# A change to a kernel

A Trainium2 kernel in Tile. Each change is traced through the code before it is run; then its result is given, and at the end why.

## The inputs

From the reference program:

~~~python
D_MODEL = 1024
BATCH = 1
SEQ = 512
DEPTH = 2
GRID_W = 64
N_MIXERS = 2
NA_HEADS = 16
NA_HEAD_DIM = D_MODEL // NA_HEADS
NA_ROWS_MAX = 8
NA_KW = 16
NA_QB = 16
NA_KC = NA_QB + NA_KW
NEG_INF = -1e30
RW_HEAD = 64
RW_HEADS = D_MODEL // RW_HEAD
RW_DECAY_LORA = max(32, int(round(1.8 * D_MODEL ** 0.5 / 32)) * 32)
RW_ICLR_LORA = max(32, int(round(1.8 * D_MODEL ** 0.5 / 32)) * 32)
RW_GATE_LORA = max(32, int(round(0.6 * D_MODEL ** 0.8 / 32)) * 32)
RW_GN_EPS = 64e-5
D_FF = 2816
LN_EPS = 1e-5
DN_ALPHA = (2 * DEPTH) ** 0.25
DN_BETA = (8 * DEPTH) ** -0.25
kernel_name = "hybrid_natten_rwkv7_macaron_deepnorm"
_drawn_inputs = setup_inputs
def setup_inputs(seed: int = 0) -> dict:
    key = jax.random.key(seed)
    ks = iter(jax.random.split(key, 32))
    D, F = D_MODEL, D_FF
    n_a = (DEPTH + 1) // 2
    n_b = DEPTH // 2
    nrm = lambda shape, s: jax.random.normal(next(ks), shape, jnp.float32) * s
    return {
        'x': nrm((BATCH, SEQ, D), 1.0),
        'ffn_w_in': nrm((DEPTH, 2, D, 2 * F), D ** -0.5),
        'ffn_w_out': nrm((DEPTH, 2, F, D), F ** -0.5 * DN_BETA),
        'ln_g': 1.0 + nrm((DEPTH, 3, D), 0.02),
        'ln_b': nrm((DEPTH, 3, D), 0.02),
        'na_w_qkv': nrm((n_a, D, 3 * D), D ** -0.5),
        'na_b_qkv': nrm((n_a, 3 * D), 0.02),
        'na_rpb': nrm((n_a, NA_HEADS, 2 * NA_ROWS_MAX - 1, 2 * NA_KW - 1), 0.02),
        'na_w_o': nrm((n_a, D, D), D ** -0.5 * DN_BETA),
        'na_b_o': nrm((n_a, D), 0.02),
        'rw_mix': jax.random.uniform(next(ks), (n_b, 6, D), jnp.float32),
        'rw_w_rkv': nrm((n_b, 3, D, D), D ** -0.5),
        'rw_w0': jax.random.uniform(next(ks), (n_b, 2, D), jnp.float32, -6.0, 0.0),
        'rw_w1': nrm((n_b, 2, D, RW_DECAY_LORA), D ** -0.5),
        'rw_w2': nrm((n_b, 2, RW_DECAY_LORA, D), 0.5 * RW_DECAY_LORA ** -0.5),
        'rw_a0': nrm((n_b, 2, D), 0.1),
        'rw_a1': nrm((n_b, 2, D, RW_ICLR_LORA), D ** -0.5),
        'rw_a2': nrm((n_b, 2, RW_ICLR_LORA, D), 0.5 * RW_ICLR_LORA ** -0.5),
        'rw_g1': nrm((n_b, D, RW_GATE_LORA), D ** -0.5),
        'rw_g2': nrm((n_b, RW_GATE_LORA, D), RW_GATE_LORA ** -0.5),
        'rw_k_k': 0.85 + nrm((n_b, D), 0.02),
        'rw_k_a': 1.0 + nrm((n_b, D), 0.02),
        'rw_r_k': nrm((n_b, RW_HEADS, RW_HEAD), 0.1),
        'rw_lnx_g': 1.0 + nrm((n_b, D), 0.02),
        'rw_lnx_b': nrm((n_b, D), 0.02),
        'rw_w_out': nrm((n_b, D, D), D ** -0.5 * DN_BETA),
    }
def setup_inputs(seed=0):
    import zlib
    import numpy as np
    out = dict(_drawn_inputs(seed))
    spreads = {}
    factors = {'na_b_qkv': 6.971,
     'na_rpb': 33.338,
     'na_b_o': 3.519,
     'rw_w1': 8.0,
     'rw_w2': 8.0,
     'rw_a0': 7.185,
     'rw_k_k': 64.0,
     'rw_k_a': 8.0,
     'rw_lnx_g': 28.653,
     'rw_lnx_b': 27.211}
    for name, (base, spread) in spreads.items():
        noise = np.random.default_rng([zlib.crc32(name.encode()), seed]).standard_normal(out[name].shape)
        drawn = base * np.exp(spread * noise) if base else spread * noise
        out[name] = __import__('jax').numpy.asarray(drawn.astype(out[name].dtype))
    for name, factor in factors.items():
        out[name] = (out[name] * factor).astype(out[name].dtype)
    return out
~~~

## The kernel

This version passes the check below. Parts that the changes do not touch are left out, as marked.

~~~python
# ... lines 1 to 3 stand in the diff
import concourse.bass as bass
import concourse.tile as tile
from concourse import mybir
from concourse.masks import make_identity
F32 = mybir.dt.float32
BF16 = mybir.dt.bfloat16
F32R = mybir.dt.float32r
I32 = mybir.dt.int32
AF = mybir.ActivationFunctionType
ALU = mybir.AluOpType
AX = mybir.AxisListType
P = 128
D = 1024
S = 512
FF = 2816
NF = FF // P
ND = D // P
NT = S // P
ROWS = 8
GW = 64
QB = 16
KW = 16
NB = GW // QB
HEADS = 16
HD = 64
# ... lines 29 to 31 left out
C_LNG, C_LNB, C_BQ, C_BK = 0, 6, 12, 13
C_MIX, C_A0, C_KK, C_KA, C_RK, C_XG, C_XB = 14, 20, 22, 23, 24, 25, 26
C_A0H, C_NKK, C_KKH, C_KA1, C_KA2 = 27, 29, 30, 31, 32
NCOLS, NCOLS_ALL = 27, 33
CH = 64
NC = S // CH
NU = 2 * NC
# ... lines 39 to 44 stand in the diff
HALF = (A, B)
def chunks(ap):
    return ap.rearrange("p (c t) -> p c t", t=CH)
def halves_of(ap):
    return ap.rearrange("p (h t) -> p h t", h=2)
def flat2(ap):
    return ap[:, :D], ap[:, D:]
def flat(ap):
    return ap.rearrange("p a b -> p (a b)")
class Trunk:
    def __init__(self, ctx, tc):
        self.tc = tc
        self.nc = tc.nc
        nc = self.nc
        self.const = ctx.enter_context(tc.tile_pool(name="const", bufs=1))
        self.ident = self.const.tile([P, P], F32, name="ident")
        make_identity(nc, self.ident)
        self.eps = self.const.tile([P, 1], F32, name="eps")
        nc.gpsimd.memset(self.eps, LN_EPS)
    @contextmanager
    def activations(self):
        with self.pool("sb") as self.sb:
            yield
# ... lines 68 to 82 left out
        for dst, src, n, mul, add in ((C_A0H, C_A0, 2, 0.5, 0.0), (C_NKK, C_KK, 1, -1.0, 0.0), (C_KKH, C_KK, 1, 0.5, 0.0),
                                      (C_KA1, C_KA, 1, 0.5, 0.0), (C_KA2, C_KA, 1, -0.5, 1.0)):
            nc.vector.tensor_scalar(self.cols[:, dst : dst + n, :], self.cols[:, src : src + n, :], mul, add, ALU.mult, ALU.add)
    def col(self, i, c):
        return self.cols[:, i, c : c + 1]
# ... lines 88 to 93 left out
    def weights(self, n, raw=2):
# ... lines 95 to 99 left out
    def bank(self, tag="bank"):
        return self.ps.tile([P, 512], F32, name=tag, tag=tag, bufs=self.banks.get(tag))
    def load_unit(self, src, chunks=None, ring=False):
        rows = P if chunks else src.shape[0]
        raw = self.raw()
        u = self.ring() if ring else self.sb_w.tile([P, 2 * D], F32R, name="w", tag="w", bufs=self.nw)
        u = u.rearrange("p (i f) -> p i f", i=2)
        dst = raw[:rows] if chunks is None else raw.rearrange("p (c f) -> p c f", c=chunks)
# ... lines 108 to 111 left out
        return self.sb_w.tile([P, 1024], F32, name="raw", tag="raw", bufs=self.nraw)
# ... lines 113 to 116 left out
        for _ in range(3):
# ... lines 118 to 120 left out
    def tmp(self):
        return self.sb.tile([P, S], F32, name="tmp", tag="tmp", bufs=4)
    def load_cols(self, w, c0, ring=False):
        return self.load_unit(w[:, c0 : c0 + P].rearrange("(c p) f -> p c f", p=P), ND, ring)
    def load_rows(self, w, r0, c0=0, ring=False):
        return self.load_unit(w[r0 : r0 + P, c0 : c0 + D], None, ring)
    def split(self, h, l, raw, eng=None):
        self.nc.scalar.activation(h, raw, AF.Copy)
        (eng or self.nc.vector).tensor_tensor(l, raw, h.bitcast(F32), ALU.subtract)
    def mm3(self, out, wh, wl, xh, xl, start, stop):
        nc = self.nc
        nc.tensor.matmul(out, wh, xh, start=start, stop=False)
        nc.tensor.matmul(out, wh, xl, start=False, stop=False)
        nc.tensor.matmul(out, wl, xh, start=False, stop=stop)
    def proj(self, u, pp, xT, half=None):
# ... lines 136 to 140 left out
    def proj_cols(self, u, xT):
        return self.proj(u, self.bank(), xT)
    def lead(self, cols, xT):
        us = [self.load_cols(w, c0, True) for w, c0 in cols]
# ... lines 145 to 150 left out
        us, pps, xT = self.led
# ... lines 152 to 162 left out
    def token_major(self, load, lhs, n, done, lag=LEAD, lead=None):
        acc = {(t, h): self.bank() for t in range(NT) for h in range(2)}
        units = {}
# ... lines 166 to 174 left out
        parts = self.lead(*lead) if lead else None
# ... lines 176 to 188 left out
        for q, pt in enumerate(banks):
# ... lines 190 to 192 left out
    def residual_norm(self, params, xT, scale=ALPHA):
# ... lines 194 to 302 left out
    def rwkv_project(self, dram, xraw, w_rkv, w1, w2, a1, g1, g2, heads):
        nc = self.nc
        with self.pool("rwa") as pool:
            k_units = [self.load_rows(w_rkv[1], c * P, ring=True) for c in range(LEAD)]
            quarters = lambda: self.ring(F32).rearrange("p (c s) -> p c s", c=4)
            xx = [q[:, c, :] for q in (quarters(), quarters()) for c in range(4)]
# ... lines 309 to 311 left out
            mixes.append(XT([self.sb.tile([P, D], F32R, name="xm", tag="x", bufs=NT) for _ in range(NT)]
# ... lines 313 to 316 left out
            def mixed(i):
                m = mixes.pop(0)
                mixes.append(m)
                for c in range(ND):
                    if i == 2:
                        (nc.gpsimd if c else nc.vector).tensor_tensor(xx[c], xraw[:, c, 0:S], xraw[:, c, 2 : S + 2], ALU.add)
                        nc.vector.scalar_tensor_tensor(xx[c], xx[c], 0.5, xraw[:, c, 1 : S + 1], ALU.mult, ALU.subtract)
                    raw = self.tmp()
                    nc.vector.scalar_tensor_tensor(raw, xx[c], self.col(C_MIX + i, c),
                                                   xraw[:, c, 1 : S + 1], ALU.mult, ALU.add)
                    self.split(*m.get(c), halves_of(raw))
                return m
            def store(dst, src):
                t = evac()
                nc.scalar.activation(t, src, AF.Copy)
                nc.sync.dma_start(dst, t)
            def rkv(i, m, cs):
                for c in cs:
                    store(dram["rkv"][i][:, c, :], self.proj_cols(self.load_cols(w_rkv[i], c * P), m))
            mk, mw = mixed(2), mixed(1)
            acc = [self.bank() for _ in range(ND)]
            for c in range(ND):
                u = k_units[c] if c < LEAD else self.load_rows(w_rkv[1], c * P)
# ... lines 340 to 346 stand in the diff
                store(dram["rkv"][1][:, o, :], acc[o])
                sq = self.tmp()
                nc.scalar.activation(sq, acc[o], AF.Square, scale=self.col(C_KK, o))
                if o == 0:
                    ss = self.bank()[:HEADS]
                nc.tensor.matmul(ss, heads_t[:, o, :], sq, start=o == 0, stop=o == ND - 1)
            iv = evac()[:HEADS]
# ... lines 354 to 359 stand in the diff
            for z in range(2):
                raw = self.tmp()[: CH + 1]
# ... lines 362 to 369 stand in the diff
                    for h in range(2):
                        pp = self.bank()
                        ws = slice(h * 512, h * 512 + 512)
                        ts = slice(t * P, t * P + P)
                        self.mm3(pp, *(wh[z][: CH + 1, i, ts] for i in range(2)), *(u[: CH + 1, i, ws] for i in range(2)), True, True)
                        th = evac()
# ... lines 376 to 383 stand in the diff
            nc.sync.dma_start(raw, g1[:, P:].rearrange("(c p) f -> p c f", p=P))
            self.split(u2[:, 0], u2[:, 1], raw)
            pg = [self.proj_cols(u, mg), self.bank()]
            for c in range(ND):
                self.mm3(halves_of(pg[1][:32, :]), u2[:, 0, c, :], u2[:, 1, c, :], *mg.get(c), c == 0, c == ND - 1)
            gn = (P, 32)
            for i, n in enumerate(gn):
                raw = self.tmp()[:n]
# ... lines 392 to 399 stand in the diff
                for i, n in enumerate(gn):
# ... lines 401 to 417 stand in the diff
        for c in range(ND):
            raw = self.tmp()
            self.nc.sync.dma_start(raw, o[:, c, :])
            self.split(*oT.get(c), halves_of(raw))
        nxt = self.new_xT()
        self.token_major(
            lambda k, ring: self.load_rows(w_out, k * P, ring=ring),
            oT.tokens, ND,
            self.residual_norm(params, nxt), lead=(lead, nxt))
        return nxt
class Heads:
    kt0 = (0, 64, 192, 256)
    def __init__(self, k, pool, bias):
        self.k, self.nc, self.pool, self.bias = k, k.nc, pool, bias
        self.slots = [k.ring().rearrange("p (i h s) -> p i h s", i=2, h=2) for _ in range(2)]
        self.qk, self.den, self.sc = {}, {}, {}
    def tile(self, name, shape, bufs, dtype=F32):
        return self.pool.tile(shape, dtype, name=name, tag=name, bufs=bufs)
    def queries_keys(self, hp, pps):
        k, nc = self.k, self.nc
        qk = self.qk[hp] = self.slots[hp % 2]
        for i, pp in enumerate(pps):
            col = k.col((C_BQ, C_BK)[i], hp)
            nc.scalar.activation(qk[:, i, 0, :], pp, AF.Identity, bias=col)
            nc.vector.scalar_tensor_tensor(qk[:, i, 1, :], pp, col, qk[:, i, 0, :].bitcast(F32), ALU.add, ALU.subtract)
    def softmax(self, hp, hh):
# ... lines 444 to 447 left out
        bt = k.tmp()[:, : 48 * ROWS]
        nc.sync.dma_start(bt, self.bias[2 * hp + hh])
        nc.scalar.activation(bt, bt, AF.Copy, scale=HD ** 0.5)
# ... lines 451 to 455 left out
        for b in range(NB):
# ... lines 457 to 460 left out
            kk = [qk[rows, 1, i, self.kt0[b] : self.kt0[b] + 256] for i in range(2)]
# ... lines 462 to 468 left out
    def transposes(self, hp, hh):
# ... lines 470 to 473 left out
        self.pt = []
        for b2 in range(2):
            pt = self.tile("pt", [P, 2, 256], 2)
            pb = k.bank()
            for j in range(2):
                for c in range(2):
                    o = (2 * j + c) * P
                    nc.tensor.transpose(pb[:, o : o + P], sc[:, b2 * 2 + j, c * P : (c + 1) * P], k.ident)
            nc.scalar.activation(flat(pt), pb, AF.Copy)
            self.pt.append(pt)
    def values(self, hp, hh):
        nc = self.nc
        hs = slice((2 * hp + hh) * HD, (2 * hp + hh + 1) * HD)
        for b in range(NB):
            for c in range(2):
                nc.tensor.matmul(self.po[:, b * P + hh * 64 : b * P + hh * 64 + 64],
                                 self.pt[b // 2][:, b % 2, c * P : (c + 1) * P], self.v[b][c][:, hs], start=c == 0, stop=c == 1)
    def outputs(self, hp, oT):
        k, nc = self.k, self.nc
        rec = self.tile("rec", [P, NB, 2], 2)
        nc.vector.reciprocal(rec, self.den[hp])
        on = k.tmp().rearrange("p (g d) -> p g d", d=HD)
        nc.vector.tensor_tensor(on, self.po.rearrange("p (g d) -> p g d", d=HD),
                                rec.rearrange("p b (h o) -> p (b h) o", o=1).broadcast_to([P, NB * 2, HD]), ALU.mult)
        pb = k.bank()
        for b in range(NB):
# ... lines 500 to 507 stand in the diff
        self.onesb = pool.tile([P, P], F32, name="onesb")
        self.eye = consts["eye"]
        for n in ("tri", "mask", "onesb"):
            nc.sync.dma_start(getattr(self, n), consts[n])
        raw = self.tile("e", [P, S], 2)
# ... lines 513 to 641 stand in the diff
            c0 = s // 2
            n = 16 - c0
            tm = tile_("tm", [P, 256])
            tv = tm[:, : s * n].rearrange("p (a b) -> p a b", b=n)
# ... lines 646 to 656 stand in the diff
                                         zc[h * 64 + d * 32 : h * 64 + d * 32 + 32, 4 * i : 4 * i + 4], AF.Copy)
        lo, hi = (slice(0, 32), slice(64, 96)), (slice(32, 64), slice(96, 128))
        p1 = k.bank("p").rearrange("p (u t) -> p u t", t=32)
        for h in range(2):
            for u in range(NU):
# ... lines 662 to 735 stand in the diff
        self.s = [t.rearrange("p (i h c s) -> p i h c s", i=2, h=2, c=self.n) for t in tiles]
    def get(self, c, half=None):
        return tuple(self.s[c // self.n][:, i, :, c % self.n] if half is None else self.s[c // self.n][:, i, half, c % self.n]
                     for i in range(2))
    def tokens(self, c, t):
        return tuple(self.s[c // self.n][:, i, t // 2, c % self.n, t % 2 * P : (t % 2 + 1) * P] for i in range(2))
    def put(self, k, q, t, src):
        h, l = (self.s[q][:, j, t // 2, :, t % 2 * P : (t % 2 + 1) * P] for j in range(2))
        k.split(h, l, src.rearrange("p (n t) -> p n t", n=4))
class XRaw:
    def __init__(self, k, pool):
        self.x = pool.tile([P, ND, S + 2], F32, name="xraw")
        k.nc.vector.memset(self.x[:, :, 0:1], 0.0)
        k.nc.vector.memset(self.x[:, :, S + 1 : S + 2], 0.0)
    def put(self, k, q, t, src):
        for n in range(4):
            dst = self.x[:, 4 * q + n, 1 : S + 1].rearrange("p (r c) -> p r c", r=ROWS)[:, :, t * QB : (t + 1) * QB]
            src_n = src[:, n * P : (n + 1) * P].rearrange("p (c r) -> p r c", r=ROWS)
            if q:
                k.nc.vector.tensor_copy(dst, src_n)
            else:
                k.nc.scalar.activation(dst, src_n, AF.Copy)
def trunk_kernel(tc, x, ffn_w_in, ffn_w_out, ln_g, ln_b, cols, w_qkv, b_qkv, bias, mask, w_o, b_o,
                 w_rkv, w1, w2, a1, a2, g1, g2, rw_out, heads, tri, smask, onesb, eye, out):
    nc = tc.nc
    with ExitStack() as ctx:
        k = Trunk(ctx, tc)
        k.ln_g, k.ln_b = ln_g, ln_b
        k.load_cols_params(cols)
# ... lines 765 to 771 stand in the diff
        with k.activations(), k.psum(bank=8), k.weights(3):
            k.load_x(grid(x))
            xT = k.new_xT()
            for t in range(NT):
                k.to_channels(t, k.x[t], xT, (k.bank(), k.bank()))
            list(k.lead(k.ffn_lead(ffn_w_in[0, 0]), xT))
            xT = k.ffn(xT, ffn_w_in[0, 0], ffn_w_out[0, 0], 0, k.new_xT, k.attention_lead(w_qkv))
            xT = k.attention(xT, w_qkv, b_qkv, bias, mask, w_o, b_o, 1, k.ffn_lead(ffn_w_in[0, 1]))
            xT = k.ffn(xT, ffn_w_in[0, 1], ffn_w_out[0, 1], 2, k.new_xT, k.ffn_lead(ffn_w_in[1, 0]))
            with k.pool("xr") as xp:
                xraw = XRaw(k, xp)
                k.ffn(xT, ffn_w_in[1, 0], ffn_w_out[1, 0], 3, lambda: xraw)
# ... lines 784 to 790 stand in the diff
            k.ffn(xT, ffn_w_in[1, 1], ffn_w_out[1, 1], 5, lambda: None)
            k.store_x(rows(out[0]))
def bias_grid(rpb):
    q = np.arange(P)
    m, kr = np.arange(48), np.arange(ROWS)
    dr = np.broadcast_to(kr[None, None, :] - (q % ROWS)[:, None, None] + ROWS - 1, (P, 48, ROWS))
    dc = np.broadcast_to(m[None, :, None] - (q // ROWS)[:, None, None] - 1 + 16, (P, 48, ROWS))
    pad = np.pad(rpb, ((0, 0), (0, 0), (16, 17)))
    return np.ascontiguousarray(pad[:, dr, dc].reshape(HEADS, P, 48 * ROWS))
def window_mask():
# ... lines 801 to 803 left out
    for i, b in enumerate((0, 1, 3)):
        start = np.clip(b * QB + q - KW // 2, 0, GW - KW)[:, None]
        col = np.clip(b * QB - KW // 2, 0, GW - QB - KW) + j[None, :]
        out[:, i] = np.where((col >= start) & (col < start + KW), 0.0, NEG)
    return out
def scan_constants():
    p, t = np.arange(P)[:, None], np.arange(P)[None, :]
    same = p // CH == t // CH
    tri = np.stack([same & (p <= t), same & (p >= t)], 1)
    s, t = p % CH, np.arange(CH)[None, :]
    mask = np.stack([np.stack([s < t, m], 1) for m in (s <= t, s <= CH - 1 - t)], 1)
    eye = np.arange(32)[None, :, None] == 2 * np.arange(16)[None, None, :] + (np.arange(P) % 2)[:, None, None]
    heads = np.arange(HEADS)[None, None, :] == 2 * np.arange(ND)[None, :, None] + (np.arange(P) // CH)[:, None, None]
    f = lambda a: np.ascontiguousarray(a, dtype=np.float32)
    return dict(heads=f(heads), tri=f(tri), smask=f(mask), onesb=f(same), eye=f(eye))
def arrange(i):
# ... lines 820 to 824 left out
    a = dict(
# ... lines 826 to 831 left out
        a1=c(i["rw_a1"][0].transpose(1, 0, 2).reshape(D, 2 * CH)), a2=c(np.stack([np.pad(i["rw_a2"][0][z], ((z * CH, CH - z * CH), (0, 0))) for z in range(2)], 1)),
        g1=i["rw_g1"][0], g2=i["rw_g2"][0], rw_out=i["rw_w_out"][0], **scan_constants())
    return {n: c(v) for n, v in a.items()}
def kernel(**inputs):
# ... lines 836 to 839 left out
    for name, a in arrange(inputs).items():
        arrays[f"in_{name}_dram"] = a
        args.append(nc.dram_tensor(f"in_{name}_dram", a.shape, mybir.dt.from_np(a.dtype), kind="ExternalInput").ap())
    args.append(nc.dram_tensor("out_0_dram", (1, S, D), F32, kind="ExternalOutput").ap())
# ... lines 844 to 847 left out
~~~

## The check

Each version is built for the chip and then run in the instruction-level simulator with its race detector on. The run must end, and the outputs must be finite and agree with the reference within bounds. A version can fail by a data race, a semaphore race, a deadlock, NaN or inf, wrong values, a read of memory that it has not written, or a refusal by the build. The simulator fills memory that was never written with NaN and refuses most reads of bytes that still belong to an earlier tile. Tile gives a tile its slot at its first write; tiles of one tag take their slots in the order in which the code first writes them, while other ready work may be reordered; a deadlock over slots is found when the kernel is built.

## Change 1, to the kernel above

~~~diff
--- before.py
+++ after.py
@@ -1,3 +1,4 @@
+import itertools
 import math
 from contextlib import ExitStack, contextmanager
 import numpy as np
@@ -39,6 +40,8 @@
 RING = 11
 LEAD = 4
 NBUF = 10
+MANUAL = {mybir.EngineType.PE}
+ROOM = (0.7, 1.0, 0.9)
 DECAY = math.exp(-0.5)
 GN_EPS = 64e-5
 A, B = slice(0, 64), slice(64, 128)
@@ -340,7 +343,6 @@
                 for o in range(ND):
                     self.mm3(halves_of(acc[o]), u[:, 0, o * P : (o + 1) * P], u[:, 1, o * P : (o + 1) * P],
                              *mk.get(c), c == 0, c == ND - 1)
-            mv = mixed(3)
             heads_t = self.tmp()[:, : ND * HEADS].rearrange("p (c h) -> p c h", c=ND)
             nc.sync.dma_start(heads_t, heads)
             for o in range(ND):
@@ -354,6 +356,11 @@
             nc.vector.tensor_scalar(iv, ss, 1e-24, None, ALU.max)
             nc.vector.reciprocal(iv, iv)
             nc.sync.dma_start(dram["iv"], iv)
+            for c in range(ND):
+                t = self.tmp()
+                nc.vector.scalar_tensor_tensor(t, xx[c], self.col(C_MIX + 3, c), xraw[:, c, 1 : S + 1], ALU.mult, ALU.add)
+                nc.sync.dma_start(dram["xv"][:, c, :], t)
+            mr = mixed(0)
             pw = self.proj_cols(self.load_cols(w1, 0), mw)
             wt = evac()
             nc.scalar.activation(wt, pw, AF.Tanh)
@@ -362,8 +369,8 @@
                 nc.sync.dma_start(raw[0:CH], wt[z * CH : (z + 1) * CH])
                 nc.vector.memset(raw[CH:], 1.0)
                 self.split(wh[z][: CH + 1, 0, :], wh[z][: CH + 1, 1, :], raw)
-            rkv(2, mv, range(2))
-            mg = mixed(5)
+            rkv(0, mr, range(2))
+            ma = mixed(4)
             for z in range(2):
                 u = self.load_unit(w2[z])
                 for t in range(NT):
@@ -376,8 +383,8 @@
                         nc.scalar.activation(th, pp, AF.Tanh, scale=0.5)
                         nc.vector.tensor_scalar(th, th, -0.5 * DECAY, -0.5 * DECAY, ALU.mult, ALU.add)
                         nc.sync.dma_start(dram["lw"][:, z, t, ws], th)
-            rkv(2, mv, range(2, ND))
-            mr = mixed(0)
+            mg = mixed(5)
+            store(dram["ah"], self.proj_cols(self.load_cols(a1, 0), ma))
             u = self.load_cols(g1, 0)
             u2 = pool.tile([P, 2, ND, 32], F32R, name="g1b")
             raw = self.tmp()[:, : ND * 32].rearrange("p (c f) -> p c f", c=ND)
@@ -392,8 +399,7 @@
                 nc.scalar.activation(raw, pg[i][:n], AF.Tanh, scale=0.5)
                 nc.vector.tensor_scalar(raw, raw, 0.5, 0.5, ALU.mult, ALU.add)
                 self.split(gh[i][:n, 0, :], gh[i][:n, 1, :], raw)
-            rkv(0, mr, range(2))
-            ma = mixed(4)
+            rkv(0, mr, range(2, 4))
             ug = [self.load_rows(g2, 0), self.load_unit(g2[P:, :])]
             for c in range(ND):
                 pp = self.bank()
@@ -401,17 +407,11 @@
                     cs = slice(c * P, c * P + P)
                     self.mm3(pp, ug[i][:n, 0, cs], ug[i][:n, 1, cs], gh[i][:n, 0, :], gh[i][:n, 1, :], i == 0, i == 1)
                 store(dram["g"][:, c, :], pp)
-            rkv(0, mr, range(2, ND))
-            store(dram["ah"], self.proj_cols(self.load_cols(a1, 0), ma))
-    def rwkv_scan(self, dram, consts, a2):
+            rkv(0, mr, range(4, ND))
+    def rwkv_scan(self, dram, consts, a2, w_v):
         with self.pool("rwb") as pool:
-            scan = Scan(self, pool, dram, consts, a2)
-            scan.prepare(0)
-            for hp in range(HEADS // 2):
-                scan.chain(hp)
-                if hp + 1 < HEADS // 2:
-                    scan.prepare(hp + 1)
-                scan.finish(hp)
+            scan = Scan(self, pool, dram, consts, a2, w_v)
+            scan.run()
     def rwkv_out(self, o, w_out, ln, lead):
         params = self.ln_params(ln)
         oT = self.new_xT()
@@ -500,8 +500,8 @@
             nc.tensor.transpose(pb[:, b * P : (b + 1) * P], flat(on[:, 2 * b : 2 * b + 2, :]), k.ident)
         k.split(*oT.get(hp), halves_of(pb))
 class Scan:
-    def __init__(self, k, pool, dram, consts, a2):
-        self.k, self.nc, self.pool, self.dram, self.a2 = k, k.nc, pool, dram, a2
+    def __init__(self, k, pool, dram, consts, a2, w_v):
+        self.k, self.nc, self.pool, self.dram, self.a2, self.w_v = k, k.nc, pool, dram, a2, w_v
         nc = self.nc
         self.tri = pool.tile([P, 2, P], F32, name="tri")
         self.mask = pool.tile([P, 2, 2, CH], F32, name="mask")
@@ -513,129 +513,201 @@
         nc.sync.dma_start(raw, dram["ah"])
         self.ah = pool.tile([P, 2, S], F32R, name="ah")
         k.split(self.ah[:, 0, :], self.ah[:, 1, :], raw)
-        self.az = [pool.tile([P, 2, 4, CH], F32, name=f"az{i}") for i in range(NBUF)]
-        for t in self.az:
-            nc.gpsimd.memset(t[96:P, :, :, 0:32], 0.0)
+        self.xv = pool.tile([P, ND, S], F32, name="xv")
+        for c in range(ND):
+            nc.sync.dma_start(self.xv[:, c, :], dram["xv"][:, c, :])
+        self.units = [(pool.tile([P, 2, 4, 2, CH], F32, name=f"xs{i}"), pool.tile([P, 2, 4, CH], F32, name=f"az{i}"),
+                       pool.tile([P, 2, 4, CH], F32, name=f"tb{i}")) for i in range(NBUF)]
+        for _, az, _ in self.units:
+            nc.gpsimd.memset(az[96:P, :, :, 0:32], 0.0)
         self.free = list(range(NBUF))
-        self.taken, self.st = {}, {}
+        self.taken, self.st, self.py = {}, {}, {}
     def tile(self, tag, shape, bufs=1):
         return self.pool.tile(shape, F32, name=tag, tag=tag, bufs=bufs)
-    def take_az(self, hp, z, q):
+    def take(self, hp, z, q):
         if q == 0:
             self.free += self.taken.pop((hp - 2, 0) if z else (hp - 3, 1), [])
         i = self.free.pop(0)
         self.taken.setdefault((hp, q), []).append(i)
-        return self.az[i]
-    def prepare(self, hp):
+        self.st[hp].units.append(self.units[i])
+        return self.units[i]
+    def run(self):
+        with self.k.tc.manual_schedule(engines=MANUAL):
+            self.load(0)
+            list(self.front(0, 0))
+            for n in range(-2, HEADS // 2):
+                self.slot(n)
+            self.finish(HEADS // 2 - 1)
+            list(self.gate(HEADS // 2 - 1))
+    def slot(self, n):
+        if n >= 1:
+            self.finish(n - 1)
+        if self.has(n + 1):
+            self.invert(n + 1)
+        if self.has(n + 3):
+            self.load(n + 3)
+        parts = [[(self.front, n + 2, 1), (self.grams, n + 2, 0), (self.values, n + 1, 0), (self.tails, n + 2, 0), (self.gate, n - 1)],
+                 [(self.grams, n + 2, 1), (self.values, n + 1, 1), (self.tails, n + 2, 1), (self.bonus, n + 1), (self.turn, n + 1),
+                  (self.front, n + 3, 0), (self.merge, n + 1)]]
+        for half, part in enumerate(parts):
+            work = itertools.chain(*(f(*a) for f, *a in part if self.has(a[0])))
+            if self.has(n):
+                due = 0.0
+                for s in range(4 * half, 4 * half + 4):
+                    for room in self.step(n, s):
+                        due += room
+                        while due > 0:
+                            due -= next(work, 100.0)
+            for _ in work:
+                pass
+    @staticmethod
+    def has(hp):
+        return 0 <= hp < HEADS // 2
+    def load(self, hp):
         k, nc, tile_ = self.k, self.nc, self.tile
-        kk, r, v, iv = (tile_(n, [P, S], b) for n, b in (("k", 2), ("r", 2), ("v", 2), ("iv", 1)))
-        for dst, src in ((kk, self.dram["rkv"][1]), (r, self.dram["rkv"][0]), (v, self.dram["rkv"][2])):
+        p = self.st[hp] = Pair()
+        p.k, p.r, p.iv = (tile_(n, [P, S], b) for n, b in (("k", 2), ("r", 2), ("iv", 1)))
+        for dst, src in ((p.k, self.dram["rkv"][1]), (p.r, self.dram["rkv"][0])):
             nc.sync.dma_start(dst, src[:, hp, :])
         for h in range(2):
-            nc.sync.dma_start(iv[HALF[h]], self.dram["iv"][2 * hp + h : 2 * hp + h + 1, :].broadcast_to([CH, S]))
+            nc.sync.dma_start(p.iv[HALF[h]], self.dram["iv"][2 * hp + h : 2 * hp + h + 1, :].broadcast_to([CH, S]))
         raw = tile_("a2r", [P, 2, P])
         nc.sync.dma_start(raw, self.a2[:, :, hp * P : (hp + 1) * P])
-        a2u = self.pool.tile([P, 2, 2, P], F32R, name="a2u", tag="a2u", bufs=1)
-        k.split(a2u[:, 0], a2u[:, 1], raw)
-        pc = tile_("pc", [CH, NC, 2, 2], 4)
-        kkh = tile_("kkh", [P, S])
-        nc.vector.scalar_tensor_tensor(kkh, kk, k.col(C_KKH, hp), iv, ALU.mult, ALU.mult)
-        qd = tile_("qd", [P, NU, 32], 2)
-        qc = tile_("qc", [P, NU, 32], 2)
-        kzs, xs, tbs, azs = None, [], [], []
-        for z in range(2):
-            way = slice(None, None, -1) if z else slice(None)
-            lw = tile_("lw", [P, NT, P], 2)
-            nc.sync.dma_start(lw, self.dram["lw"][:, z, :, hp * P : (hp + 1) * P])
-            pi = k.bank("a")
-            for t in range(NT):
-                nc.tensor.matmul(pi[:, t * P : (t + 1) * P], lw[:, t, :], self.tri[:, z, :], start=True, stop=True)
-            pa = k.bank("a")
-            k.mm3(pa, a2u[:, 0, z, :], a2u[:, 1, z, :], self.ah[:, 0, :], self.ah[:, 1, :], True, True)
-            e = tile_("e", [P, S], 2)
-            nc.scalar.activation(e, pi, AF.Exp)
-            e2 = tile_("e2", [P, S], 2)
-            nc.scalar.activation(e2, pi, AF.Exp, scale=-1.0)
-            th = tile_("th", [P, S], 2)
-            nc.scalar.activation(th, pa, AF.Tanh, scale=0.5, bias=k.col(C_A0H + z, hp))
-            ar = tile_("ar", [P, NC, 2, CH], 3)
-            bk = tile_("bk", [P, NC, 2, CH], 3)
-            at, rt = ar[:, way, 0, :], ar[:, way, 1, :]
-            bt, kt = bk[:, way, 0, way], bk[:, way, 1, way]
-            kc, ec = chunks(kk), chunks(e)
-            if z == 0:
-                a1, a0, k1, k0, e1 = at[:, :, 1:], at[:, :, 0:1], kc[:, :, 1:], kc[:, :, 0:1], ec[:, :, : CH - 1]
-            else:
-                a1, a0, k1, k0, e1 = at[:, :, : 0 : -1], at[:, :, 0:1], kc[:, :, : CH - 1], kc[:, :, CH - 1 :], ec[:, :, 1:]
-            nc.vector.scalar_tensor_tensor(a1, k1, k.col(C_NKK, hp), e1, ALU.mult, ALU.mult)
-            nc.vector.tensor_scalar(a0, k0, k.col(C_NKK, hp), None, ALU.mult)
-            nc.vector.tensor_tensor(rt, chunks(r), ec, ALU.mult)
-            end = 0 if z else CH - 1
-            pe = tile_("pe", [P, NC, 1], 3)
-            nc.vector.tensor_copy(pe[:, way], ec[:, :, end : end + 1])
+        p.a2u = self.pool.tile([P, 2, 2, P], F32R, name="a2u", tag="a2u", bufs=1)
+        k.split(p.a2u[:, 0], p.a2u[:, 1], raw)
+        p.pc = tile_("pc", [CH, NC, 2, 2], 4)
+        p.qd = tile_("qd", [P, NU, 32], 2)
+        p.qc = tile_("qc", [P, NU, 32], 2)
+        p.units, p.ar, p.bk, p.pe = [], [], [], []
+    def front(self, hp, z):
+        k, nc, tile_ = self.k, self.nc, self.tile
+        p = self.st[hp]
+        way = slice(None, None, -1) if z else slice(None)
+        if z == 0:
+            nc.vector.scalar_tensor_tensor(p.iv, p.k, k.col(C_KKH, hp), p.iv, ALU.mult, ALU.mult)
+        lw = tile_("lw", [P, NT, P], 2)
+        nc.sync.dma_start(lw, self.dram["lw"][:, z, :, hp * P : (hp + 1) * P])
+        pi = k.bank("a")
+        for t in range(NT):
+            nc.tensor.matmul(pi[:, t * P : (t + 1) * P], lw[:, t, :], self.tri[:, z, :], start=True, stop=True)
+        yield 0.85
+        pa = k.bank("a")
+        k.mm3(pa, p.a2u[:, 0, z, :], p.a2u[:, 1, z, :], self.ah[:, 0, :], self.ah[:, 1, :], True, True)
+        e = tile_("e", [P, S], 2)
+        nc.scalar.activation(e, pi, AF.Exp)
+        e2 = tile_("e2", [P, S], 2)
+        nc.scalar.activation(e2, pi, AF.Exp, scale=-1.0)
+        th = tile_("th", [P, S], 2)
+        nc.scalar.activation(th, pa, AF.Tanh, scale=0.5, bias=k.col(C_A0H + z, hp))
+        ar = tile_("ar", [P, NC, 2, CH], 2)
+        bk = tile_("bk", [P, NC, 2, CH], 2)
+        at, rt = ar[:, way, 0, :], ar[:, way, 1, :]
+        bt, kt = bk[:, way, 0, way], bk[:, way, 1, way]
+        kc, ec = chunks(p.k), chunks(e)
+        if z == 0:
+            a1, a0, k1, k0, e1 = at[:, :, 1:], at[:, :, 0:1], kc[:, :, 1:], kc[:, :, 0:1], ec[:, :, : CH - 1]
+        else:
+            a1, a0, k1, k0, e1 = at[:, :, : 0 : -1], at[:, :, 0:1], kc[:, :, : CH - 1], kc[:, :, CH - 1 :], ec[:, :, 1:]
+        nc.vector.scalar_tensor_tensor(a1, k1, k.col(C_NKK, hp), e1, ALU.mult, ALU.mult)
+        nc.vector.tensor_scalar(a0, k0, k.col(C_NKK, hp), None, ALU.mult)
+        nc.vector.tensor_tensor(rt, chunks(p.r), ec, ALU.mult)
+        end = 0 if z else CH - 1
+        pe = tile_("pe", [P, NC, 1], 3)
+        nc.vector.tensor_copy(pe[:, way], ec[:, :, end : end + 1])
+        for h in range(2):
+            nc.vector.tensor_copy(p.pc[:, :, z, h : h + 1], pe[HALF[h]])
+        kz = tile_("kz", [P, S], 2)
+        nc.scalar.activation(kz, th, AF.Identity, scale=k.col(C_KA1, hp), bias=k.col(C_KA2, hp))
+        nc.vector.tensor_tensor(kz, kz, p.k, ALU.mult)
+        nc.vector.tensor_tensor(kt, chunks(kz), chunks(e2), ALU.mult)
+        nc.vector.tensor_tensor(e2, p.iv, e2, ALU.mult)
+        nc.vector.scalar_tensor_tensor(bt, chunks(th), 1.0, chunks(e2), ALU.add, ALU.mult)
+        if z:
+            nc.vector.tensor_tensor(kz, p.kz, kz, ALU.add)
+        p.kz = kz
+        p.ar.append(ar)
+        p.bk.append(bk)
+        p.pe.append(pe)
+        yield 0.65
+    def grams(self, hp, z):
+        k, nc = self.k, self.nc
+        p = self.st[hp]
+        ar, bk = p.ar[z], p.bk[z]
+        for q in range(2):
+            x, az, _ = self.take(hp, z, q)
+            ss, us = slice(q * 4, q * 4 + 4), slice(z * NC + q * 4, z * NC + q * 4 + 4)
             for h in range(2):
-                nc.vector.tensor_copy(pc[:, :, z, h : h + 1], pe[HALF[h]])
-            kz = tile_("kz", [P, S], 3)
-            nc.scalar.activation(kz, th, AF.Identity, scale=k.col(C_KA1, hp), bias=k.col(C_KA2, hp))
-            nc.vector.tensor_tensor(kz, kz, kk, ALU.mult)
-            nc.vector.tensor_tensor(kt, chunks(kz), chunks(e2), ALU.mult)
-            nc.vector.tensor_tensor(e2, kkh, e2, ALU.mult)
-            nc.vector.scalar_tensor_tensor(bt, chunks(th), 1.0, chunks(e2), ALU.add, ALU.mult)
-            if z:
-                nc.vector.tensor_tensor(kz, kzs, kz, ALU.add)
-            kzs = kz
-            for q in range(2):
-                x = tile_("xs", [P, 2, 4, 2, CH], NBUF)
-                az = self.take_az(hp, z, q)
-                xs.append(x)
-                azs.append(az)
-                ss, us = slice(q * 4, q * 4 + 4), slice(z * NC + q * 4, z * NC + q * 4 + 4)
-                for h in range(2):
-                    hs = HALF[h]
-                    nc.sync.dma_start(x[A, h], ar[hs, ss])
-                    pg = k.bank("g")
-                    for j in range(4):
-                        nc.tensor.matmul(pg[:, j * P : (j + 1) * P], flat(bk[hs, q * 4 + j]), flat(ar[hs, q * 4 + j]), start=True, stop=True)
-                    src = pg.rearrange("p (u a t) -> p u a t", u=4, a=2)
-                    mask = self.mask[:, z].rearrange("p (o a) t -> p o a t", o=1)
-                    nc.vector.tensor_tensor(x[B, h], src[B], mask[B].broadcast_to([CH, 4, 2, CH]), ALU.mult)
-                    nc.vector.tensor_tensor(az[A, h], src[A, :, 1, :], mask[A, :, 1, :].broadcast_to([CH, 4, CH]), ALU.mult)
-                    for d in range(2):
-                        nc.scalar.activation(qd[h * 64 + d * 32 : h * 64 + d * 32 + 32, us, :],
-                                             src[d * 32 : d * 32 + 32, :, 0, d * 32 : d * 32 + 32], AF.Copy)
-                    nc.scalar.activation(qc[h * 64 : h * 64 + 32, us, :], src[0:32, :, 0, 32:64], AF.Copy)
-            bke = bk.rearrange("p s a t -> p s (a t)")
-            nc.gpsimd.tensor_tensor(bke, bke, pe.broadcast_to([P, NC, 2 * CH]), ALU.mult)
-            for q in range(2):
-                tb = tile_("tb", [P, 2, 4, CH], NBUF)
-                tbs.append(tb)
-                for h in range(2):
-                    hs = HALF[h]
-                    pt = k.bank("g")[:, : 4 * CH]
-                    for j in range(4):
-                        nc.tensor.transpose(pt[:, j * CH : (j + 1) * CH], flat(bk[hs, q * 4 + j]), k.ident[hs, hs])
-                    nc.scalar.activation(tb[:, h], chunks(pt), AF.Copy)
-        nc.vector.scalar_tensor_tensor(kzs, r, k.col(C_RK, hp), kzs, ALU.mult, ALU.mult)
+                hs = HALF[h]
+                nc.sync.dma_start(x[A, h], ar[hs, ss])
+                pg = k.bank("g")
+                for j in range(4):
+                    nc.tensor.matmul(pg[:, j * P : (j + 1) * P], flat(bk[hs, q * 4 + j]), flat(ar[hs, q * 4 + j]), start=True, stop=True)
+                src = pg.rearrange("p (u a t) -> p u a t", u=4, a=2)
+                mask = self.mask[:, z].rearrange("p (o a) t -> p o a t", o=1)
+                nc.vector.tensor_tensor(x[B, h], src[B], mask[B].broadcast_to([CH, 4, 2, CH]), ALU.mult)
+                nc.vector.tensor_tensor(az[A, h], src[A, :, 1, :], mask[A, :, 1, :].broadcast_to([CH, 4, CH]), ALU.mult)
+                for d in range(2):
+                    nc.scalar.activation(p.qd[h * 64 + d * 32 : h * 64 + d * 32 + 32, us, :],
+                                         src[d * 32 : d * 32 + 32, :, 0, d * 32 : d * 32 + 32], AF.Copy)
+                nc.scalar.activation(p.qc[h * 64 : h * 64 + 32, us, :], src[0:32, :, 0, 32:64], AF.Copy)
+                yield 0.87
+        bke = bk.rearrange("p s a t -> p s (a t)")
+        nc.gpsimd.tensor_tensor(bke, bke, p.pe[z].broadcast_to([P, NC, 2 * CH]), ALU.mult)
+    def tails(self, hp, z):
+        k, nc = self.k, self.nc
+        p = self.st[hp]
+        for q in range(2):
+            for h in range(2):
+                hs = HALF[h]
+                pt = k.bank("g")[:, : 4 * CH]
+                for j in range(4):
+                    nc.tensor.transpose(pt[:, j * CH : (j + 1) * CH], flat(p.bk[z][hs, q * 4 + j]), k.ident[hs, hs])
+                nc.scalar.activation(p.units[2 * z + q][2][:, h], chunks(pt), AF.Copy)
+                yield 0.25
+    def values(self, hp, half):
+        k, nc, tile_ = self.k, self.nc, self.tile
+        p = self.st[hp]
+        if half == 0:
+            p.wv = tile_("wv", [P, ND, P])
+            nc.sync.dma_start(p.wv, self.w_v[:, hp * P : (hp + 1) * P].rearrange("(c p) f -> p c f", p=P))
+            p.v = tile_("v", [P, S], 2)
+        for t in (2 * half, 2 * half + 1):
+            ts = slice(t * P, (t + 1) * P)
+            pv = k.bank("g")[:, :P]
+            for c in range(ND):
+                nc.tensor.matmul(pv, p.wv[:, c, :], self.xv[:, c, ts], start=c == 0, stop=c == ND - 1)
+                if c % 4 == 3 and c < ND - 1:
+                    yield 0.87
+            nc.scalar.activation(p.v[:, ts], pv, AF.Copy)
+            yield 0.87
+    def bonus(self, hp):
+        k, nc, tile_ = self.k, self.nc, self.tile
+        p = self.st[hp]
+        nc.vector.scalar_tensor_tensor(p.kz, p.r, k.col(C_RK, hp), p.kz, ALU.mult, ALU.mult)
         pr = k.bank("a")
-        nc.tensor.matmul(pr, self.onesb, kzs, start=True, stop=True)
-        bon = tile_("bon", [P, S], 3)
-        nc.vector.tensor_tensor(bon, pr, v, ALU.mult)
-        vt = tile_("vt", [P, NC, 2, 2, CH], 2)
-        nc.vector.memset(vt[A, 0], 0.0)
-        vr = tile_("th", [P, S], 2)
-        nc.scalar.activation(vr[:, ::-1], v, AF.Copy)
+        nc.tensor.matmul(pr, self.onesb, p.kz, start=True, stop=True)
+        p.bon = tile_("bon", [P, S], 3)
+        nc.vector.tensor_tensor(p.bon, pr, p.v, ALU.mult)
+        yield 0.85
+    def turn(self, hp):
+        k, nc, tile_ = self.k, self.nc, self.tile
+        p = self.st[hp]
+        p.vt = tile_("vt", [P, NC, 2, 2, CH], 2)
+        nc.vector.memset(p.vt[A, 0], 0.0)
+        vr = tile_("vr", [P, S])
+        nc.scalar.activation(vr[:, ::-1], p.v, AF.Copy)
         for z in range(2):
             pv = k.bank("p")
             for t in range(NT):
-                nc.tensor.transpose(pv[:, t * P : (t + 1) * P], (vr if z else v)[:, t * P : (t + 1) * P], k.ident)
+                nc.tensor.transpose(pv[:, t * P : (t + 1) * P], (vr if z else p.v)[:, t * P : (t + 1) * P], k.ident)
             for j in range(2):
-                nc.scalar.activation(vt[B, j::2, z], pv[HALF[j]].rearrange("p (t h i) -> p t h i", t=NT, h=2), AF.Copy)
-        self.invert(azs, qd, qc)
-        self.st[hp] = (xs, tbs, azs, vt, pc, bon)
-    def invert(self, azs, qd, qc):
-        k, nc, tile_ = self.k, self.nc, self.tile
+                nc.scalar.activation(p.vt[B, j::2, z], pv[HALF[j]].rearrange("p (t h i) -> p t h i", t=NT, h=2), AF.Copy)
+            yield 0.43
+    def invert(self, hp):
+        nc, tile_ = self.nc, self.tile
+        p = self.st[hp]
         qs = tile_("qs", [P, 32, 32])
-        nc.vector.transpose(flat(qs), qd.rearrange("p u (t o) -> p t u o", o=1).broadcast_to([P, 32, NU, 2]))
+        nc.vector.transpose(flat(qs), p.qd.rearrange("p u (t o) -> p t u o", o=1).broadcast_to([P, 32, NU, 2]))
         zs = tile_("zs", [P, 32, 16])
         nc.sync.dma_start(zs, self.eye)
         for s in range(31, 0, -1):
@@ -646,11 +718,14 @@
             nc.gpsimd.tensor_tensor(tv, qs[:, s, 0:s].rearrange("p (a o) -> p a o", o=1).broadcast_to([P, s, n]),
                                     zs[:, s : s + 1, c0:].broadcast_to([P, s, n]), ALU.mult)
             nc.gpsimd.tensor_tensor(zs[:, 0:s, c0:], zs[:, 0:s, c0:], tv, ALU.add)
-        zc = tile_("zc", [P, NU, 32])
-        nc.vector.transpose(zc.rearrange("p u (c w) -> p c u w", w=2), zs.rearrange("p i c -> p c i"))
-        zt = tile_("zt", [P, NU, 32])
-        nc.vector.transpose(flat(zt), flat(zc))
-        for i, az in enumerate(azs):
+        p.zc, p.zt = p.qd, qs.rearrange("p a b -> p (a b)")[:, : NU * 32].rearrange("p (u t) -> p u t", u=NU)
+        nc.vector.transpose(p.zc.rearrange("p u (c w) -> p c u w", w=2), zs.rearrange("p i c -> p c i"))
+        nc.vector.transpose(flat(p.zt), flat(p.zc))
+    def merge(self, hp):
+        k, nc = self.k, self.nc
+        p = self.st[hp]
+        zc, zt, qc = p.zc, p.zt, p.qc
+        for i, (_, az, _) in enumerate(p.units):
             for h in range(2):
                 for d in range(2):
                     nc.scalar.activation(az[64 + d * 32 : 96 + d * 32, h, :, d * 32 : d * 32 + 32],
@@ -662,74 +737,82 @@
                 nc.tensor.matmul(p1[hi[h], u], qc[lo[h], u], zt[lo[h], u], start=True, stop=True)
         for h in range(2):
             nc.scalar.activation(qc[hi[h]], p1[hi[h]], AF.Copy)
+        yield 0.7
         p2 = k.bank("p").rearrange("p (u t) -> p u t", t=32)
         for h in range(2):
             for u in range(NU):
                 nc.tensor.matmul(p2[lo[h], u], qc[hi[h], u], zc[hi[h], u], start=True, stop=True)
-        for i, az in enumerate(azs):
+        for i, (_, az, _) in enumerate(p.units):
             for h in range(2):
                 nc.scalar.activation(az[64:96, h, :, 32:64], p2[lo[h], 4 * i : 4 * i + 4], AF.Copy)
-    def chain(self, hp):
+        yield 1.2
+    def step(self, hp, s):
         k, nc, tile_ = self.k, self.nc, self.tile
-        xs, tbs, azs, vt, pc, _ = self.st[hp]
-        py = [k.bank("y").rearrange("p (s i) -> p s i", s=NC) for _ in range(2)]
+        p = self.st[hp]
+        vt = p.vt
+        if s == 0:
+            self.py[hp] = k.bank("y").rearrange("p (h t i) -> p h t i", h=2, t=NT)
         zh = [(z, h) for z in range(2) for h in range(2)]
-        for s in range(NC):
-            x, az, tb = ([t[2 * z + s // 4] for z in range(2)] for t in (xs, azs, tbs))
-            last = s == NC - 1
-            pw = k.bank("c").rearrange("p (n z h i) -> p n z h i", n=2, z=2, h=2)
-            yo = {(z, h): py[h][HALF[(s + z) % 2], s] for z, h in zh}
+        x, az, tb = zip(*(p.units[2 * z + s // 4] for z in range(2)))
+        last = s == NC - 1
+        pw = k.bank("c").rearrange("p (n z h i) -> p n z h i", n=2, z=2, h=2)
+        tok = (s, NC - 1 - s)
+        yo = {(z, h): self.py[hp][HALF[tok[z] % 2], h, tok[z] // 2] for z, h in zh}
+        for z, h in zh:
+            nc.tensor.matmul(pw[B, 0, z, h], x[z][:, h, s % 4, 0, :], vt[:, s, z, h], start=True, stop=True)
+        mw = tile_("mw", [P, 2, 2, CH], 2)
+        m, wr = mw[A], mw[B]
+        nc.scalar.activation(wr, pw[B, 0], AF.Copy)
+        if not last and s:
+            pcb = p.pc[:, s].rearrange("p z (h o) -> p z h o", o=1).broadcast_to([CH, 2, 2, CH])
+            nc.vector.tensor_tensor(m, vt[A, s], pcb, ALU.mult)
+        for z, h in zh:
+            nc.tensor.matmul(yo[z, h], x[z][:, h, s % 4, 1, :], vt[:, s, z, h], start=s < NC // 2, stop=False)
+        yield ROOM[0]
+        for z, h in zh:
+            nc.tensor.matmul(pw[A, 0, z, h], az[z][B, h, s % 4, :], wr[:, z, h], start=True, stop=True)
+        nc.scalar.activation(vt[A, s], pw[A, 0], AF.Copy)
+        yield ROOM[1]
+        if not last:
             for z, h in zh:
-                nc.tensor.matmul(pw[B, 0, z, h], x[z][:, h, s % 4, 0, :], vt[:, s, z, h], start=True, stop=True)
-            wr = tile_("wr", [P, 2, 2, CH], 2)
-            nc.scalar.activation(wr[B], pw[B, 0], AF.Copy)
-            if not last and s:
-                m = tile_("m", [CH, 2, 2, CH], 2)
-                pcb = pc[:, s].rearrange("p z (h o) -> p z h o", o=1).broadcast_to([CH, 2, 2, CH])
-                nc.vector.tensor_tensor(m, vt[A, s], pcb, ALU.mult)
-            for z, h in zh:
-                nc.tensor.matmul(yo[z, h], x[z][:, h, s % 4, 1, :], vt[:, s, z, h], start=True, stop=False)
-            for z, h in zh:
-                nc.tensor.matmul(pw[A, 0, z, h], az[z][B, h, s % 4, :], wr[B, z, h], start=True, stop=True)
-            nc.scalar.activation(vt[A, s], pw[A, 0], AF.Copy)
-            if not last:
-                for z, h in zh:
-                    nc.tensor.matmul(pw[A, 1, z, h], tb[z][:, h, s % 4, :], vt[:, s, z, h], start=True, stop=True)
-                if s:
-                    nc.vector.tensor_tensor(vt[A, s + 1], pw[A, 1], m, ALU.add)
-                else:
-                    nc.vector.tensor_copy(vt[A, s + 1], pw[A, 1])
-            for z, h in zh:
-                nc.tensor.matmul(yo[z, h], az[z][A, h, s % 4, :], vt[A, s, z, h], start=False, stop=True)
-        self.py = py
+                nc.tensor.matmul(pw[A, 1, z, h], tb[z][:, h, s % 4, :], vt[:, s, z, h], start=True, stop=True)
+            if s:
+                nc.vector.tensor_tensor(vt[A, s + 1], pw[A, 1], m, ALU.add)
+            else:
+                nc.vector.tensor_copy(vt[A, s + 1], pw[A, 1])
+        for z, h in zh:
+            nc.tensor.matmul(yo[z, h], az[z][A, h, s % 4, :], vt[A, s, z, h], start=False, stop=s >= NC // 2)
+        yield ROOM[2]
     def finish(self, hp):
         k, nc, tile_ = self.k, self.nc, self.tile
-        bon, py = self.st.pop(hp)[-1], self.py
-        y = tile_("yt", [P, NT, 2, CH])
-        for h in range(2):
-            t = tile_("yh", [P, NC, CH], 2)
-            nc.scalar.activation(t, py[h], AF.Copy)
-            nc.vector.tensor_tensor(y[A, :, h], t[A, 0::2], t[A, ::-2], ALU.add)
-            nc.vector.tensor_tensor(y[B, :, h], t[B, 1::2], t[B, NC - 2 :: -2], ALU.add)
+        y = self.st[hp].y = tile_("yt", [P, NT, 2, CH])
+        nc.scalar.activation(y, self.py.pop(hp).rearrange("p h t i -> p t h i"), AF.Copy)
         sm = tile_("sm", [P, 4, NT, 2], 2)
         def over(i):
             return sm[:, i].rearrange("p t (h o) -> p t h o", o=1).broadcast_to([P, NT, 2, CH])
         nc.vector.tensor_reduce(sm[:, 0], y, AX.X, ALU.add)
         nc.vector.tensor_scalar(sm[:, 0], sm[:, 0], 1.0 / HD, None, ALU.mult)
         nc.vector.tensor_tensor(y, y, over(0), ALU.subtract)
-        y2 = tile_("yh", [P, NC, CH], 2).rearrange("p (t h) i -> p t h i", h=2)
+        y2 = tile_("yh", [P, NT, 2, CH])
         nc.scalar.activation(y2, y, AF.Square)
         nc.vector.tensor_reduce(sm[:, 1], y2, AX.X, ALU.add)
         k.rsqrt(sm[:, 2], sm[:, 1], sm[:, 3], 1.0 / HD, GN_EPS)
         nc.vector.tensor_tensor(y, y, over(2), ALU.mult)
-        g = tile_("g", [P, S])
+    def gate(self, hp):
+        k, nc = self.k, self.nc
+        p = self.st.pop(hp)
+        bon = p.bon
+        g = self.tile("yh", [P, S])
         nc.sync.dma_start(g, self.dram["g"][:, hp, :])
         pt = k.bank("p")
         for t in range(NT):
-            nc.tensor.transpose(pt[:, t * P : (t + 1) * P], flat(y[:, t]), k.ident)
+            nc.tensor.transpose(pt[:, t * P : (t + 1) * P], flat(p.y[:, t]), k.ident)
         nc.vector.scalar_tensor_tensor(bon, pt, k.col(C_XG, hp), bon, ALU.mult, ALU.add)
         nc.vector.scalar_tensor_tensor(bon, bon, k.col(C_XB, hp), g, ALU.add, ALU.mult)
         nc.sync.dma_start(self.dram["o"][:, hp, :], bon)
+        yield 0.43
+class Pair:
+    pass
 class XT:
     def __init__(self, tiles):
         self.n = ND // len(tiles)
@@ -765,7 +848,7 @@
         dp = ctx.enter_context(tc.tile_pool(name="dram", bufs=1, space=bass.MemoryType.DRAM))
         def dt(name, shape):
             return dp.tile(shape, F32, name=name)
-        dram = dict(rkv=[dt(f"d_{n}", [P, ND, S]) for n in "rkv"], g=dt("d_g", [P, ND, S]), o=dt("d_o", [P, ND, S]),
+        dram = dict(rkv=[dt(f"d_{n}", [P, ND, S]) for n in "rkv"], xv=dt("d_xv", [P, ND, S]), g=dt("d_g", [P, ND, S]), o=dt("d_o", [P, ND, S]),
                     ah=dt("d_ah", [P, S]), lw=dt("d_lw", [P, 2, NT, D]), iv=dt("d_iv", [HEADS, S]), x=dt("d_x", [S, D]))
         grid = lambda ap: lambda t: ap.rearrange("(r c) d -> c r d", r=ROWS)[t * QB : (t + 1) * QB]
         rows = lambda ap: lambda t: ap[t * P : (t + 1) * P, :]
@@ -784,7 +867,7 @@
                 k.store_x(grid(dram["x"]))
                 k.rwkv_project(dram, xraw.x, w_rkv, w1, w2, a1, g1, g2, heads)
         with k.psum(a=2, g=2, p=1, c=1, y=2):
-            k.rwkv_scan(dram, dict(tri=tri, mask=smask, onesb=onesb, eye=eye), a2)
+            k.rwkv_scan(dram, dict(tri=tri, mask=smask, onesb=onesb, eye=eye), a2, w_rkv[2])
         with k.activations(), k.psum(bank=8), k.weights(3):
             k.load_x(rows(dram["x"]))
             xT = k.rwkv_out(dram["o"], rw_out, 4, k.ffn_lead(ffn_w_in[1, 1]))
~~~

### Trace

1. Hunks in order.
 - Constants: `MANUAL = {PE}`, `ROOM`.
 - `rwkv_project`: `mixed(3)` gives way to `tmp` tiles sent to `dram["xv"]`. The order of mixes becomes 0, 4, 5. `rkv(2, ...)` is gone and `rkv(0, ...)` is split as 0-1, 2-3, 4-7.
 - `Scan.__init__`: adds `xv` [P,8,512], and fixed `xs`, `az`, `tb` triples.
 - `run`/`slot`: a software pipeline under `manual_schedule(engines=MANUAL)`.
 - `load`, `front`, `grams`, `tails`, `values`, `bonus`, `turn`, `merge`: `prepare` in pieces. Tags `ar`, `bk`, `kz` go from 3 to 2 bufs; `iv` stays at 1.
 - `invert`: `zc` reuses `qd`, `zt` reuses `qs`.
 - `step`: `m` and `wr` share `mw`. Output goes to one `y` bank [h,t,i], with `start=s < NC // 2`.
 - `finish`/`gate`: split, with `yh` at 1 buf. The `dram` dict gains `xv`.

2. Mixes. `mixes` rotates by `pop(0)` and append. The number of entries is in left-out lines. In order the calls are 2, 1, 0, 4, 5. `mk` is consumed before `mixed(0)`. `mw` is read by `pw` after `mixed(0)`, so two entries suffice at that point. `mixed(4)` follows; `mr` is still used by `rkv(0, mr, range(4, ND))` at the end, after `mixed(4)` and `mixed(5)`. Are there enough entries? The old code held mv over `mixed(5)`: calls 2,1,3,5,0,4, with `mv` (third call) last read before `mixed(0)` (fifth), and `mw` (second) read before the fourth. In the new code `mr` (third) is read after the fifth call, so it survives only if there are three entries. The old `mg` (fourth) was used after `mixed(0)` (fifth), and old `mw` (second) was read after `mixed(3)` (third). The list's construction is partly left out, so this place is undecided and is not guessed at.

3. `xv`. Each chunk is written by `nc.sync.dma_start(dram["xv"][:, c, :], t)` for c = 0..7 and read back in `__init__` after being declared in the dict. `xx[c]` is the difference left by `mixed(2)`, and later mixes do not rewrite it. Sound.

4. Space. Growth in the scan: `xv` 16 KiB, `wv` 4, `vr` 2. Shrinkage: `ar` and `bk` 4 each, `kz` 2, `kkh` 2, `zc` and `zt` 2 each, `yh` 2, `g` 2, `m`/`wr` 2. The sum is about zero, so space is not the concern.

5. Unit recycling. `take(hp, z, q)` frees (hp-2, 0) for z=0 is not the text: it pops `(hp - 2, 0) if z else (hp - 3, 1)`, where the second element is q in `taken`'s key `(hp, q)`. Taking (2,1,0) frees pair 0's q=0 units in slot 0 half 1, after steps 0-3 of pair 0, which are the readers of q=0 (`2 * z + s // 4`). Good. (3,0,0) in slot 1 frees (0,1), whose pair ended in slot 0. Pairs 0 to 2 up to (2,0) use 4+4+2 = 10 units, exactly NBUF. Closed.

6. Single-buffer tags. `load(n + 3)` writes `iv` and `a2u` at the start of slot n, but `front(n + 2, 1)` later in that slot still reads the old ones. Does this lock? The new DMA and split merely wait. Front's readers need nothing from pair n+3, and the split's engines are not in `MANUAL`, so other ready work may pass. `r(n+3)` waits for `bonus(n+1)`, which precedes `front(n+3, 0)`. No cycle.

7. `kz`, now 2 bufs. Is a tile still live when the third is first written? Run it by hand:
 - before slot -2: `front(0,0)` writes K00.
 - slot -2 half 0: `front(0,1)` writes K01, adds K00 into it, `p.kz = kz`. K00 is finished; K01 stays for `bonus(0)`.
 - slot -2 half 1: `front(1,0)` writes K10 into K00's slot.
 - slot -1 half 0: `front(1,1)` first writes K11 by `nc.scalar.activation(kz, th, AF.Identity, ...)`. The two slots hold K01 and K10. K10's last reader is `tensor_tensor(kz, p.kz, kz, ALU.add)`, inside `front(1,1)` and dependent on K11 itself. K01's last reader is the matmul `nc.tensor.matmul(pr, self.onesb, p.kz, ...)` in `bonus(0)`.
 - slot -1 half 1: the parts run `grams(1,1)`, `values(0,1)`, `tails(1,1)`, `bonus(0)`. `has(-1)` is false, so `for _ in work` simply drains them in that order.

8. What does `grams(1,1)` need? Its matmul reads `bk[hs, q * 4 + j]` of (1,1). `kt` in that tile is written by `tensor_tensor(kt, chunks(kz), chunks(e2), ALU.mult)` from K11. So grams(1,1) on PE waits for K11, K11 waits for K01's slot, and K01's slot waits for `bonus(0)`'s matmul on PE, which the code issues after grams(1,1). PE is the engine in `MANUAL`, whose name and use say that its order is the written one. PE matmuls also start and complete in program order, as the Trainium skill's TensorE page states. The wait is closed into a ring: PE grams(1,1), vector `kt`, scalar K11, PE bonus(0). With the former 3 bufs K11 would have had its own slot.

9. The output bank. Formerly `py[h]` gave each h a bank and, in each step, each z its own partition half. Now at s=0, (0,0) and (0,1) both write HALF[0] of one bank, columns 0-63 and 256-319, both with `start=True`, before either's second matmul. The Trainium skill's PSUM page says a first matmul clears the bits over the whole 2 KiB bank on the quadrants it writes. So (0,1) clears (0,0)'s bits, and (0,0)'s `start=False` matmul with `az` overwrites the x part. Token 6's bits (z=1, s=1) are also cleared by z=0's start for token 2 at s=2, so at s=6 the forward pass overwrites it. On the chip that is finite and wrong, and it is visible only in a run.

10. Other places. `zt` over `qs` is written after the loop's last read, and `zc` over `qd` after the transpose that read it; tile tracking orders both. `y` bufs 2 at one bank per pair is ample. `mw[A]` and `mw[B]` are disjoint halves. `yh` serves `y2`, then `g`, in order.

11. Weighing. Two faults stand. The slot ring over `kz` is found when the kernel is built, before any value is computed, provided PE keeps the written order. The wiped accumulation bits would give wrong values on a chip if the build got through. The expected first failure is the deadlock, with the wiped bits second.

Verdict before the run: it deadlocks (chance of passing: 5 in 100).

### Result

The version deadlocked.

~~~text
DeadlockException: Deadlock detected!
Tile vt_12514 (needed by I-12515, InstMemset from kernel.py::696) is waiting for a slot of tag 'vt' (without tag= or offset=, a tile's tag is its name) of pool 'rwb' (bufs=2); all of that tag's slots are held by vt_11131, vt_11805.
Tile wv_11518 (needed by I-11519, InstDMACopy from kernel.py::672) is waiting for a slot of tag 'wv' (without tag= or offset=, a tile's tag is its name) of pool 'rwb' (bufs=1); all of that tag's slots are held by wv_10990.
Tile k_11373 (needed by I-11376, InstDMACopy from kernel.py::571) is waiting for a slot of tag 'k' (without tag= or offset=, a tile's tag is its name) of pool 'rwb' (bufs=2); all of that tag's slots are held by k_10579, k_10897.
Tile iv_10899 (needed by I-10902, InstDMACopy from kernel.py::573) is waiting for a slot of tag 'iv' (without tag= or offset=, a tile's tag is its name) of pool 'rwb' (bufs=1); all of that tag's slots are held by iv_10581.
Tile r_11374 (needed by I-11377, InstDMACopy from kernel.py::571) is waiting for a slot of tag 'r' (without tag= or offset=, a tile's tag is its name) of pool 'rwb' (bufs=2); all of that tag's slots are held by r_10580, r_10898.
Tile lw_11828 (needed by I-11829, InstDMACopy from kernel.py::589) is waiting for a slot of tag 'lw' (without tag= or offset=, a tile's tag is its name) of pool 'rwb' (bufs=2); all of that tag's slots are held by lw_11150, lw_11400.
Tile kz_10938 (needed by I-10939, InstActivation from kernel.py::620) is waiting for a slot of tag 'kz' (without tag= or offset=, a tile's tag is its name) of pool 'rwb' (bufs=2); all of that tag's slots are held by kz_10620, kz_10792.
Tile a2r_12079 (needed by I-12080, InstDMACopy from kernel.py::575) is waiting for a slot of tag 'a2r' (without tag= or offset=, a tile's tag is its name) of pool 'rwb' (bufs=1); all of that tag's slots are held by a2r_11380.
[cut]
~~~

## Trying a fix

Steps 7 and 8 found this ring: `kz_10938` is `front(1,1)`'s tile, held off by `kz_10620` of `front(0,1)` and `kz_10792` of `front(1,0)`, `bufs=2`. PE must reach `bonus` before `grams(n+2,1)`. Step 9's independent fault, the repeated `start=True` in `y`, is mended too.

~~~diff
--- before.py
+++ after.py
@@ -548,5 +548,5 @@
             self.load(n + 3)
         parts = [[(self.front, n + 2, 1), (self.grams, n + 2, 0), (self.values, n + 1, 0), (self.tails, n + 2, 0), (self.gate, n - 1)],
-                 [(self.grams, n + 2, 1), (self.values, n + 1, 1), (self.tails, n + 2, 1), (self.bonus, n + 1), (self.turn, n + 1),
+                 [(self.values, n + 1, 1), (self.bonus, n + 1), (self.grams, n + 2, 1), (self.tails, n + 2, 1), (self.turn, n + 1),
                   (self.front, n + 3, 0), (self.merge, n + 1)]]
         for half, part in enumerate(parts):
@@ -768,5 +768,5 @@
             nc.vector.tensor_tensor(m, vt[A, s], pcb, ALU.mult)
         for z, h in zh:
-            nc.tensor.matmul(yo[z, h], x[z][:, h, s % 4, 1, :], vt[:, s, z, h], start=s < NC // 2, stop=False)
+            nc.tensor.matmul(yo[z, h], x[z][:, h, s % 4, 1, :], vt[:, s, z, h], start=s == 0 and h == 0, stop=False)
         yield ROOM[0]
         for z, h in zh:
~~~

`values` and `bonus` need nothing from the waiting `kz`, so PE frees its slot before `grams(n+2,1)`. A third buffer would add 2 KiB to a pool counted at about 205 KiB. One start per partition half leaves later columns' bits clear, so they overwrite once and then add. The main remaining risk is step 2: if `mixes` holds two entries, `mixed(5)` overwrites `mr` before `rkv` finishes, giving wrong values. Chance of passing: 60 in 100.

The patched version stopped with an error in the simulator.

~~~text
RuntimeError: I-11650: start=False matmul into y_11388 outside an open accumulation group in that PSUM bank (none started, already stopped, or the data belongs to another group): missing start=True?
~~~

### A second try, on top of the first

The `kz` deadlock is gone; the first patch fell short on the `y` groups. Each half of `y_11388` is now one group, opened by one start, but `stop=s >= NC // 2` stayed per column. At s=4 the `az` matmul for z=0, h=0 stops that half's group, and the next one, h=1 in the same half, is a `start=False` outside it. `I-11650` is likely that matmul. Each half needs its stop only on its last write: s=7, h=1, where z=0 ends at token 7 and z=1 at token 0. Step 2's open point is mended too: `mr`, the third mix, is read after the fifth. With two entries, likely since the old order never held three, `mixed(5)` overwrites it. All of `rkv(0, mr, ...)` must precede `mixed(5)`.

~~~diff
--- before.py
+++ after.py
@@ -384,4 +384,5 @@
                         nc.vector.tensor_scalar(th, th, -0.5 * DECAY, -0.5 * DECAY, ALU.mult, ALU.add)
                         nc.sync.dma_start(dram["lw"][:, z, t, ws], th)
+            rkv(0, mr, range(2, ND))
             mg = mixed(5)
             store(dram["ah"], self.proj_cols(self.load_cols(a1, 0), ma))
@@ -400,5 +401,4 @@
                 nc.vector.tensor_scalar(raw, raw, 0.5, 0.5, ALU.mult, ALU.add)
                 self.split(gh[i][:n, 0, :], gh[i][:n, 1, :], raw)
-            rkv(0, mr, range(2, 4))
             ug = [self.load_rows(g2, 0), self.load_unit(g2[P:, :])]
             for c in range(ND):
@@ -408,5 +408,4 @@
                     self.mm3(pp, ug[i][:n, 0, cs], ug[i][:n, 1, cs], gh[i][:n, 0, :], gh[i][:n, 1, :], i == 0, i == 1)
                 store(dram["g"][:, c, :], pp)
-            rkv(0, mr, range(4, ND))
     def rwkv_scan(self, dram, consts, a2, w_v):
         with self.pool("rwb") as pool:
@@ -782,5 +781,5 @@
                 nc.vector.tensor_copy(vt[A, s + 1], pw[A, 1])
         for z, h in zh:
-            nc.tensor.matmul(yo[z, h], az[z][A, h, s % 4, :], vt[A, s, z, h], start=False, stop=s >= NC // 2)
+            nc.tensor.matmul(yo[z, h], az[z][A, h, s % 4, :], vt[A, s, z, h], start=False, stop=last and h == 1)
         yield ROOM[2]
     def finish(self, hp):
~~~

Per half the group now opens at s=0, h=0 and closes at s=7, h=1, with every other write between them; `finish` reads the bank afterwards. The former kernel already stopped one half while the other stayed open, so halves appear to be tracked apart. The `rkv` move leaves at most two mixes live. What remains is wrong values from the fp32 `values` product or another hidden fault late in the scan. Chance of passing: 77 in 100.

The patched version passed the check.

The runs confirm that the order of work closes the ring and that `y` passes as one group per partition half; the patched version was not run on a chip. On a chip the `start` flags cure the lost sums, while the moved `stop` matters only to the checker. The `rkv` move guesses at left-out lines that build `mixes`, no run tested it alone, and it gives up the change's placing of `rkv(0, ...)` chunks 2 to 7 around the gate products.

## Why change 1 failed

Under `MANUAL` the written PE order is an edge of the slot graph, so a matmul that frees a slot must not stand behind one that needs the tile waiting for it. The rule comes from the code's `MANUAL` and slot counts. Formerly `kz` had three slots and `prepare` issued a pair's bonus matmul before the next pair began.

Step 9 of the trace found a second fault, in the flags of the shared output bank. On the chip a start clears the written-bits of the whole bank in the quadrants it writes, as the Trainium skill's PSUM page says, so while a sum there still has matmuls to add, no other sum may begin with `start=True` in the same bank and quadrants. The simulator adds that a stop ends that group for every column of it, though on the chip the stop flag has no effect. Before the change `py[h]` gave each h a bank and, in each step, each z its own partition half, so each sum was opened and closed before the next one started there.

On a chip. The build stops while the instructions are being ordered, so no program exists and nothing reaches a chip.

On a chip. The build stops while the instructions are being ordered, so no program exists and nothing reaches a chip.

The trace in hindsight. Steps 7 and 8 decided it. That PE keeps the written order rested on the name `MANUAL`; the result supports it. Step 6 rightly found no cycle of its own in `iv` and `r`, which appear in the message as followers. Step 2 rested on left-out lines; the patched version moves the `rkv` calls so that two entries suffice. Step 9's fault was never run with its original flags, because the deadlock came first; the refusal in the first try came from the per-column stops left beside a single start per half. Step 4's sum of about zero holds as a difference, but it does not show that there is room for a third `kz` buffer.

To carry over. When a prepared stage is cut into pieces spread over pipeline slots with one engine kept in written order, and a tag loses a slot, write out the tiles alive at each first write and check that the releasing instruction on that engine does not stand behind one that needs the new tile. When sums are moved into one PSUM bank, list the starts and stops per bank and quadrant again.
